# A change to a kernel

A Trainium2 kernel in raw Bass. Each change is traced through the code before it is run; then its result is given, and at the end why.

## The inputs

From the reference program:

~~~python
D_MODEL = 1024
BATCH = 1
SEQ = 1024
DEPTH = 2
GLA_HEADS = 4
GLA_DK = 64
GLA_DV = 128
GLA_GATE_RANK = 16
GLA_TAU = 16.0
GLA_CHUNK = 64
MLA_HEADS = 4
MLA_NOPE = 128
MLA_ROPE = 64
MLA_V = 128
MLA_Q_RANK = 256
MLA_KV_RANK = 128
ROPE_THETA = 10000.0
ATTN_BLOCK = 128
D_GLA = GLA_HEADS * GLA_DV
D_MLA = MLA_HEADS * MLA_V
D_MIX = D_GLA + D_MLA
D_FF = 4 * D_MODEL
N_MOD = 6
RMS_EPS = 1e-6
IN_SIZES = (GLA_HEADS * GLA_DK, GLA_HEADS * GLA_DK, D_GLA, D_GLA, GLA_GATE_RANK,
            MLA_Q_RANK, MLA_KV_RANK, MLA_ROPE)
D_IN = sum(IN_SIZES)
DEPTH_2 = 1
HEAD_DIM = 64
D_ATTN = D_MODEL // 2
N_HEADS = D_ATTN // HEAD_DIM
DILATED_GROUPS = ((128, 1), (512, 4), (2048, 16))
N_GROUPS = len(DILATED_GROUPS)
N_QKV = 3 * N_GROUPS * N_HEADS * HEAD_DIM
D_HYENA = D_MODEL // 2
HYENA_ORDER = 2
FILTER_EMB = 33
FILTER_WIDTH = 64
DECAY_TARGET = 1e-2
FAST_DECAY_PCT = 0.3
SLOW_DECAY_PCT = 1.5
N_IN = N_QKV + D_ATTN + 3 * D_HYENA + D_HYENA + 2 * D_MODEL
LN_EPS = 1e-5
def setup_inputs(seed=0):
    out = dict(first_inputs(seed))
    for name, value in second_inputs(seed + 1).items():
        if name != "x":
            out[name + "_2"] = value
    return out
def setup_inputs(seed=0):
    import zlib
    import numpy as np
    out = dict(_drawn_inputs(seed))
    spreads = {}
    factors = {'gla_out_norm': 7.305,
     'q_a_norm': 8.0,
     'kv_a_norm': 8.0,
     'q_norm_nope': 8.0,
     'k_norm_nope': 8.0,
     'q_norm_rope': 8.0,
     'k_norm_rope': 8.0,
     'b_ada_2': 54.908,
     'b_in_2': 64.0,
     'conv_b_2': 64.0,
     'filt_freq_2': 13.216,
     'filt_bias_2': 25.211,
     'w_proj_attn_2': 10.452,
     'b_out_2': 64.0,
     'ln_b_2': 5.907,
     'filt_b2_2': 2.941,
     'filt_b3_2': 4.241}
    for name, (base, spread) in spreads.items():
        noise = np.random.default_rng([zlib.crc32(name.encode()), seed]).standard_normal(out[name].shape)
        drawn = base * np.exp(spread * noise) if base else spread * noise
        out[name] = __import__('jax').numpy.asarray(drawn.astype(out[name].dtype))
    for name, factor in factors.items():
        out[name] = (out[name] * factor).astype(out[name].dtype)
    return out
~~~

## The kernel

This version passes the check below. Parts that the changes do not touch are left out, as marked.

~~~python
import math
from contextlib import ExitStack
from dataclasses import dataclass
import numpy as np
import concourse.bass as bass
from concourse import mybir
from concourse.alu_op_type import AluOpType as ALU
F = mybir.dt.float32
R = mybir.dt.float32r
I32 = mybir.dt.int32
U8 = mybir.dt.uint8
ACT = mybir.ActivationFunctionType
AX = mybir.AxisListType
P = 128
HP = 64
S = 1024
HS = 512
# ... lines 18 to 28 left out
HALF = (slice(0, HS), slice(HS, S))
# ... lines 30 to 33 left out
    at = 0
# ... lines 35 to 59 left out
NVEC = vec_layout()
# ... lines 61 to 63 left out
        self.sem, self.n, self.at = sem, 0, {}
        Signal.every.append(self)
    def next(self, *event, by=1):
        self.n += by
        self.at[event] = self.n
        return self.sem, by
# ... lines 70 to 83 left out
def in_order(*parts):
    live = [[next(p), i, p] for i, p in enumerate(parts)]
    while live:
        first = min(live, key=lambda x: x[:2])
        first[0] = next(first[2], None)
        if first[0] is None:
            live.remove(first)
TILE = 11.3
FILTERS = 23.0
# ... lines 93 to 101 left out
def first_tile(at, step=2.4):
    return lambda k: at + step * k
def second_tile(at, step=2.4):
# ... lines 105 to 209 left out
def weight_places():
# ... lines 211 to 213 left out
    place, before, last = [], [], [None, None]
    n = 0
    for j, (key, _) in enumerate(WEIGHTS):
        if key in spare:
            place.append(spare[key])
            before.append(None)
        else:
            place.append(n % 2)
            before.append(last[n % 2])
# ... lines 223 to 225 left out
PLACE, BEFORE = weight_places()
class Memory:
    def __init__(self, nc, top):
        def sb(ctx, name, shape, dt=F):
            return ctx.enter_context(nc.sbuf_tensor(name, shape, dt))
        self.PS = top.enter_context(nc.psum_tensor("PS", [P, 8, HS], F))
        self.X = sb(top, "X", [P, 8, S])
# ... lines 233 to 238 stand in the diff
        self.ident, self.ones, self.onesbd, self.rotm = (self.const[:, i, :] for i in range(4))
        self.negm = sb(top, "negm", [P, P])
        self.lmask = sb(top, "lmask", [P, 8, P], U8)
        self.cond = sb(top, "cond", [P, S])
        self.mod = sb(top, "mod", [P, 120])
        self.mod1 = sb(top, "mod1", [P, 16])
        self.rstat = sb(top, "rstat", [P, 24])
        self.col = sb(top, "col", [P, 3])
        with ExitStack() as c:
            self.hst = sb(c, "hst", [P, S], R)
            self.wph = sb(c, "wph", [P, 2, 2, HS], R)
            self.wpl = sb(c, "wpl", [P, 2, 2, HS], R)
            with ExitStack() as c2:
                self.feat = sb(c2, "feat", [33, S])
                self.h12 = sb(c2, "h12", [P, HS])
# ... lines 254 to 272 left out
        with ExitStack() as mix:
            with ExitStack() as c:
                self.QK = sb(c, "QK", [P, 4, S])
                self.VT = sb(c, "VT", [P, 8, HS])
            self.wol = [sb(mix, "wol0", [P, 4, S], R), sb(mix, "wol1", [P, 4, S], R)]
# ... lines 278 to 281 left out
            with ExitStack() as c:
                hi, lo = sb(c, "hi1", [P, 8, S], R), sb(c, "lo1", [P, 8, S], R)
                self.norm1 = (hi, lo, self.QK, flat[:, 0:S])
                self.rang, self.rk = flat[:, S:S + HS], flat[:, S + HS:2 * S]
                self.rr = self.VT[:, 4:8, :]
                self.vf = sb(c, "vf", [P, 2, S])
                self.qd = sb(c, "qd", [P, S])
                self.kdT = sb(c, "kdT", [P, 7, P])
# ... lines 290 to 295 stand in the diff
                self.wkv = self.VT[:, 6:8, :].rearrange("p a b -> p (a b)")
                self.qp = sb(c, "qp", [P, 2, S])
                self.kp = sb(c, "kp", [P, S])
                self.rope = sb(c, "rope", [P, 2, S])
                self.pb = sb(c, "pb", [P, S + HS])
# ... lines 301 to 305 left out
                self.woh = sb(c, "woh", [P, 4, S], R)
                self.qx = [qx0, sb(c, "qx1", [P, S])]
            with ExitStack() as c:
                sb(c, "gap2", [P, 42, P * 2])
                self.wxh = sb(c, "wxh", [P, 3, S], R)
                self.wxl = sb(c, "wxl", [P, 3, S], R)
# ... lines 312 to 363 left out
def build(nc, D, out):
    Signal.every.clear()
    top = ExitStack()
    with top:
# ... lines 368 to 370 left out
        PS, X, raw, WH, WL, QK, VT = m.PS, m.X, m.raw, m.WH, m.WL, m.QK, m.VT
        ident, ones, vecs, mod, mod1 = m.ident, m.ones, m.vecs, m.mod, m.mod1
# ... lines 373 to 383 left out
        CONST, VECS = signal("const_loaded"), signal("vecs_loaded")
# ... lines 385 to 406 left out
        ML_PE, ML_ACT, ML_DVE = signal("mla_pe"), signal("mla_act"), signal("mla_dve")
# ... lines 408 to 419 left out
        CB_IN = [signal("spectrum_loaded_0"), signal("spectrum_loaded_1")]
        R_IN = [signal("gates_loaded_0"), signal("gates_loaded_1")]
        MG_PE, MG_ACT, MG_DVE = signal("merge_pe"), signal("merge_act"), signal("merge_dve")
        XB_IN, XB2_IN = signal("x_back"), [signal("x_back_2_0"), signal("x_back_2_1")]
        FO_ACT, FO_DVE = signal("wout2_act"), signal("wout2_dve")
        FN_ACT, FN_DVE, OUT = signal("final_act"), signal("final_dve"), signal("out_stored")
        SPARE = m.const[:, :, :].rearrange("p a b -> p (a b)")
        def spare_pe(pe, b, n, x=SPARE):
            for _ in range(n):
                pe.matmul(bank[b], x[:, 0:P], x, start=True, stop=True)
        def spare_norm_pe(pe):
            yield FIRST_BLOCKS - 0.8
            spare_pe(pe, 4, 2)
        def source(key):
            if key[0] == "wout":
                _, l, part, two = key
                return D["wout"][l, 2 * two:2 * two + 2, :, HS * part:HS * part + HS].rearrange("m p k -> p m k")
# ... lines 437 to 445 left out
        def table_low(j):
            key = WEIGHTS[j][0]
            src = D["dft"][1, key[1] * 4 + key[2]] if key[0] == "dft" else D["idft"][1, key[1]]
# ... lines 449 to 451 left out
        PLACES = [(WH[:, i, :], WL[:, i, :]) for i in range(2)] + [(m.wxh[:, i, :], m.wxl[:, i, :]) for i in range(3)]
# ... lines 453 to 469 left out
        def weights_sp(sp):
            for j, (key, _) in enumerate(WEIGHTS):
# ... lines 472 to 476 left out
                sp.dma_start(halves(to) if key[0] == "wout" else to, source(key)).then_inc(*W_RAW[j % 2].next(j, by=16))
                if is_table(j):
                    to, src = table_low(j)
# ... lines 480 to 482 left out
                    sp.dma_start(to[:, :], src).then_inc(*W_RAW[j % 2].next(j, by=16))
        def weights_act(act):
            for j in range(len(WEIGHTS)):
# ... lines 486 to 488 left out
                act.activation(PLACES[PLACE[j]][0], raw[:, j % 2, :], ACT.Copy).then_inc(*W_HI.next(j))
                if is_table(j):
                    act.activation(PLACES[PLACE[j]][1], table_low(j)[0][:, :], ACT.Copy).then_inc(*W_TABLE.next(j))
        def weights_dve(dve):
            for j in range(len(WEIGHTS)):
# ... lines 494 to 497 left out
                high, low = PLACES[PLACE[j]]
                dve.tensor_tensor(low, raw[:, j % 2, :], high.bitcast(F), ALU.subtract).then_inc(*W_LO.next(j))
        def weight_tile(j, k=8):
            return tuple(w.rearrange("p (k m) -> p k m", k=k) for w in PLACES[PLACE[j]])
        def ada_pool(pool):
            for k, (w, j, at) in enumerate(ADA):
# ... lines 504 to 510 left out
                if k == 104:
                    pool.wait_ge(*ADA_DOT[103])
                    pool.dma_start(m.cond[:, :], D["c_2"].partition_broadcast(P)).then_inc(*COND2_IN.next(0, by=16))
# ... lines 514 to 517 left out
                src = D["w_ada"][w, j] if w < 2 else D["w_ada_2"][j] if w == 2 else D["down_rows" if w == 3 else "out_rows"][j]
                pool.dma_start(m.adab[:, k % 2, :], src).then_inc(*ADA_IN[k % 2].next(k, by=16))
# ... lines 520 to 554 left out
        def gate_row_dve(dve, x):
            gate, ready, place, _, _, _ = gate_row(x)
            for hf in range(2):
# ... lines 558 to 561 left out
                for n in range(4):
                    dve.tensor_scalar(place[:, n * P:(n + 1) * P], ident, gate[:, 4 * hf + n:4 * hf + n + 1], None, ALU.mult).then_inc(
                        *GR_DVE.next("diagonal", x, hf))
        def gate_row_pe(pe, x):
            _, _, place, banks, _, _ = gate_row(x)
            for hf in range(2):
                yield gate_row_at(x) + 1.6 + 3.5 * hf
                pe.wait_ge(*GR_DVE["diagonal", x, hf])
                pe.matmul(bank[banks[hf]], ones[:, :], place, start=True, stop=True).then_inc(*GR_PE.next("row", x, hf))
        def gate_row_act(act, x):
            _, _, _, banks, to, free = gate_row(x)
            for hf in range(2):
# ... lines 574 to 576 left out
                act.activation(to[:, HALF[hf]], bank[banks[hf]], ACT.Copy).then_inc(*GR_ACT.next("row", x, hf))
        def setup_sp(sp):
            yield 0.0
            sp.dma_start(m.feat[:, :], D["feat"]).then_inc(*FE_FIRST.next(0, by=16))
            sp.dma_start(m.fw1[:, :], D["fw1"]).then_inc(*FE_FIRST.next(0, by=16))
            sp.dma_start(vecs[:, :], D["vecs"]).then_inc(*VECS.next(0, by=16))
            sp.dma_start(m.cond[:, :], D["c"].partition_broadcast(P)).then_inc(*COND_IN.next(0, by=16))
            sp.dma_start(m.fw2[:, :], D["fw2"]).then_inc(*FE_IN.next(0, by=16))
            sp.dma_start(m.fw3[:, :], D["fw3"]).then_inc(*FE_IN.next(0, by=16))
            sp.dma_start(m.w4[:, :, :, :].rearrange("p a b c -> p (a b c)"), D["fw4"]).then_inc(*W4_IN.next(0, by=16))
            for dst, name in ((ident, "ident"), (ones, "ones"), (m.onesbd, "onesbd"), (m.rotm, "rotm"), (m.negm, "negm")):
                sp.dma_start(dst[:, :], D[name]).then_inc(*CONST.next(0, by=16))
            sp.dma_start(m.fso[0:1, 0, :, :], D["fbias"]).then_inc(*FBIAS_IN.next(0, by=16))
            yield 2.0
            sp.dma_start(m.lmask[:, :, :], D["lmask"]).then_inc(*LM_IN.next(0, by=16))
            for nt in range(8):
                sp.dma_start(m.dec[:, nt, :], D["decay"][nt]).then_inc(*DEC_IN.next(0, by=16))
            for i in range(8):
                sp.dma_start(X[:, i, :], D["xT"][i * P:(i + 1) * P, :]).then_inc(*X_IN.next(0, by=16))
        def setup_pool(pool):
            yield 0.0
            pool.memset(m.ft[:, 0, :], 1.0).then_inc(*FE_POOL.next("ones"))
# ... lines 599 to 604 left out
        def feature_angle(dve, event, x, k, r):
            dve.wait_ge(*FE_DVE.now())
            for n, c in enumerate((C1, C2)):
# ... lines 608 to 611 left out
        def setup_dve(dve):
# ... lines 613 to 630 left out
            dve.wait_ge(*CONST[0])
            feature_low(dve, 1)
        def feature_low(dve, hf):
            rows = slice(64, P)
            dve.wait_ge(*FE_ACT["high", hf])
            dve.tensor_tensor(m.hst[rows, HALF[hf]], m.h3[rows, HALF[hf]], m.hst[rows, HALF[hf]].bitcast(F),
                              ALU.subtract).then_inc(*FE_DVE.next("low", hf))
# ... lines 638 to 641 left out
        def setup_weights_dve(dve):
            for cs in range(2):
# ... lines 644 to 646 left out
                for o in range(2):
                    dve.tensor_tensor(m.wpm[:, cs, o, :], m.w4[:, o, 0, :], m.w4[:, o, 1, :],
                                      ALU.subtract if cs else ALU.add).then_inc(*WPM.next("sum", cs, o))
            for cs in range(2):
                yield (21.5, 38.9)[cs]
                for o in range(2):
                    dve.wait_ge(*FE_ACT["weights", cs, o])
                    dve.tensor_tensor(m.wpl[:, cs, o, :], m.wpm[:, cs, o, :], m.wph[:, cs, o, :].bitcast(F),
                                      ALU.subtract).then_inc(*WPM.next("low", cs, o))
# ... lines 656 to 667 left out
        def setup_act(act):
# ... lines 669 to 673 left out
            for i in range(2):
                yield 12.0 + 7 * i
                act.wait_ge(*FE_DVE["angle", i])
                act.activation(m.h12[:, :], m.fred[:, 1, 0:HS], ACT.Sin, bias=0.0).then_inc(*FE_ACT.next(i))
            for hf in range(2):
# ... lines 679 to 682 left out
                act.activation(m.hst[:, HALF[hf]], m.h3[:, HALF[hf]], ACT.Copy).then_inc(*FE_ACT.next("high", hf))
        def setup_weights_act(act):
            for cs in range(2):
                yield (14.0, 22.5)[cs]
                for o in range(2):
                    act.wait_ge(*WPM["sum", cs, o])
                    act.activation(m.wph[:, cs, o, :], m.wpm[:, cs, o, :], ACT.Copy).then_inc(*FE_ACT.next("weights", cs, o))
        def setup_pe(pe):
            yield 0.0
            early = m.ft[:, 0, :]
            rows = [slice(0, 64), slice(64, P)]
            pe.wait_ge(*FE_POOL["ones"])
            spare_pe(pe, 7, 1, early)
            pe.wait_ge(*FE_FIRST[0])
            for hf in range(2):
                mm = pe.matmul(PS[rows[hf], 0, :], m.fw1[:, :], m.feat[:, HALF[hf]], start=True, stop=True)
            mm.then_inc(*FE_PE.next(0))
            spare_pe(pe, 7, 4, early)
            yield 13.0
            pe.wait_ge(*FE_IN[0])
            pe.wait_ge(*FE_ACT[0])
            for hf in range(2):
                mm = pe.matmul(PS[rows[hf], 1, :], m.fw2[rows[hf], :], m.h12[rows[hf], :], start=True, stop=True)
            mm.then_inc(*FE_PE.next(1))
            spare_pe(pe, 7, 4, early)
            yield 20.5
            pe.wait_ge(*FE_ACT[1])
            for hf in range(2):
                pe.matmul(bank[2 + hf], m.fw3[rows[hf], :], m.h12[rows[hf], :], start=True, stop=True).then_inc(
                    *FE_PE.next(2, hf))
            spare_pe(pe, 7, 4, early)
# ... lines 714 to 716 left out
        def filters_pe(pe):
            for cs, nt, at in FILTER_TICKS:
                yield FILTERS + 12 + at
                par, n4 = nt // 4, nt % 4
                if cs == 0 and nt == 0:
                    pe.wait_ge(*CONST[0])
                    pe.wait_ge(*W4_IN[0])
                    pe.wait_ge(*FE_ACT[2, 0])
                    for o in range(2):
                        pe.matmul(PS[0:1, o, :], m.h3[R64, 0:1], m.w4[R64, o, 0, :], start=True,
                                  stop=True).then_inc(*FI_PE.next("middle", o))
                if cs == 0 and nt in (0, 2):
                    pe.wait_ge(*FE_DVE["low", nt // 2])
                for o in range(2):
                    if nt == 0:
                        pe.wait_ge(*WPM["low", cs, o])
                    if nt > 1 or cs:
                        pe.wait_ge(*FI_DVE["value", (cs, nt - 2, o) if nt > 1 else (0, 6 + nt, o)])
                    tokens = slice(par + 256 * n4, par + 256 * n4 + 255, 2)
                    pe.matmul(filter_bank(nt, o), m.hst[:, tokens], m.wph[:, cs, o, :], start=True, stop=False)
                    pe.matmul(filter_bank(nt, o), m.hst[:, tokens], m.wpl[:, cs, o, :], start=False, stop=True).then_inc(
                        *FI_PE.next(cs, nt, o))
        def filters_dve(dve):
            for cs, nt, at in FILTER_TICKS:
# ... lines 741 to 743 left out
                for o in range(2):
                    s = (2 * nt + o) % 4
                    dve.wait_ge(*FI_PE[cs, nt, o])
                    if 16 * cs + 2 * nt + o > 3:
                        was = (cs, nt - 2, o) if nt > 1 else (0, nt + 6, o)
                        dve.wait_ge(*FI_ACT["high", was])
# ... lines 750 to 782 left out
        def filter_spectra_pe(pe):
            for cs in range(2):
                for mt in range(4):
                    j = TILE_OF["dft", cs, mt][0]
                    wh, wl = weight_tile(j)
                    for nt in range(8):
                        yield filter_tick(cs, mt, nt)
                        par = nt // 4
                        if mt == 0:
                            pe.wait_ge(*FI_DVE["low", (cs, nt, 0)])
                            pe.wait_ge(*FI_POOL["low", (cs, nt, 1)])
                        if nt == 0:
                            pe.wait_ge(*W_TABLE[j])
                        if nt % 4 == 0 and (cs or mt):
                            was = (cs, mt - 1) if mt else (0, 3)
                            pe.wait_ge(*(FI_DVE["sum", was, 1] if par else FI_ACT["even", was, 1]))
                        for w, r in ((wh, m.hh), (wh, m.hl), (wl, m.hh)):
                            for o in range(2):
                                mm = pe.matmul(bank[2 * o + par], w[:, nt, :], r[:, nt, o, :],
                                               start=nt % 4 == 0 and w is wh and r is m.hh,
                                               stop=nt % 4 == 3 and w is wl)
                        if cs == 0 and mt == 3 or nt in (3, 7):
                            mm.then_inc(*W_MM.next(j, nt))
                            W_MM.at[j,] = W_MM.n
# ... lines 807 to 873 left out
        FIRST_SUMS = FILTERS + 93.5
        FIRST_ROOTS = FILTERS + 94.5
        FIRST_BLOCKS = filter_tick(1, 3, 7) + 4.8
        def first_norm_pe(pe):
# ... lines 878 to 882 left out
        def first_norm_act(act):
# ... lines 884 to 954 left out
        def half_norm_pe(pe, l, part):
# ... lines 956 to 1004 left out
        def half_norm_act(act, l, part):
# ... lines 1006 to 1040 left out
        def gemm_by_halves_pe(pe, j, at, hi, lo, b, free, step=1.4):
# ... lines 1042 to 1053 left out
        def gemm_pe(pe, j, at, hi, lo, b, first, free, step=1.4):
# ... lines 1055 to 1091 left out
        def win_first_pe(pe, l):
# ... lines 1093 to 1101 left out
        def win_pe(pe, l):
# ... lines 1103 to 1119 left out
        def win_act(act, l):
# ... lines 1121 to 1186 left out
        def rope_act(act):
            for hf in range(2):
                for x in range(2):
                    yield rope_at(hf) + 6 + 0.5 * x
                    act.wait_ge(*RO_DVE["angle", hf, 1])
                    act.activation(m.rr[:, 2 * hf + x, :], m.rr[:, 2 * hf + x, :], ACT.Sin, bias=0.0).then_inc(
                        *RO_ACT.next(hf, x))
# ... lines 1194 to 1196 left out
        def mixer_table(act, l):
# ... lines 1198 to 1376 left out
        def gla_levels_pe(pe, l):
            for pr in range(2):
                q, k = QK[:, 2 * pr, :], QK[:, 2 * pr + 1, :]
                before = None
                for lv in [7] + list(range(7)):
                    lhs, rhs = (k, q) if lv == 7 else (LEVEL[:, lv % 2, :],) * 2
                    for g4 in range(2):
# ... lines 1384 to 1393 left out
                        for x in range(4):
                            c = slice((4 * g4 + x) * P, (4 * g4 + x + 1) * P)
                            for hd in range(2):
                                rows = slice(64 * hd, 64 * hd + 64)
# ... lines 1398 to 1451 left out
        def gla_exponents_dve(dve, l):
            for pr in range(2):
                for u in range(4):
                    hd, hf = divmod(u, 2)
                    a1, a2 = X[:, u % 2, HALF[0]], X[:, u % 2, HALF[1]]
                    yield unit_norm_at(l, pr) + ((5.8, 6.5, 14.8, 17.4) if pr else (5.8, 8.4, 14.8, 19.2))[u]
                    dve.wait_ge(*GL_ACT["spread", l, 4 * pr + u])
                    dve.scalar_tensor_tensor(out=a1, in0=m.vf[:, hd, HALF[hf]], scalar=0.0, in1=a1, op0=ALU.min,
                                             op1=ALU.subtract).then_inc(*DVE_OWN.next())
                    dve.wait_ge(*DVE_OWN.now())
                    dve.scalar_tensor_tensor(out=a2, in0=a2, scalar=-0.5, in1=a1, op0=ALU.mult, op1=ALU.add).then_inc(
# ... lines 1463 to 1479 left out
        def gla_outputs_act(act, l):
            for pr in range(2):
                for hd in range(2):
                    for g4 in range(2):
                        yield out_at(l, pr) + 4.4 * (2 * hd + g4) + 3.7
                        act.wait_ge(*GL_PE["out", l, pr, hd, g4])
                        act.activation(QK[:, 2 * pr + hd, HALF[g4]], bank[2 if g4 else 7], ACT.Copy).then_inc(
                            *GL_ACT.next("out", l, pr, hd, g4))
        def gla_squares_act(act, l):
            for pr in range(2):
                for u in range(4):
                    hd, hf = divmod(u, 2)
                    a1 = X[:, u % 2, HALF[0]]
# ... lines 1493 to 1498 left out
                    act.activation(a1, QK[:, 2 * pr + hd, HALF[hf]], ACT.Square, bias=0.0).then_inc(
                        *GL_ACT.next("square", l, 4 * pr + u))
        def gla_spread_act(act, l):
            for pr in range(2):
                for u in range(4):
                    hd, hf = divmod(u, 2)
                    a1, a2 = X[:, u % 2, HALF[0]], X[:, u % 2, HALF[1]]
# ... lines 1506 to 1508 left out
                    act.activation(a1, m.vf[:, hd, HALF[hf]], ACT.Abs, bias=0.0).then_inc(*ACT_OWN.next())
                    act.wait_ge(*ACT_OWN.now())
                    act.activation(a1, a1, ACT.Exp, bias=0.0, scale=-1.0).then_inc(*ACT_OWN.next())
# ... lines 1512 to 1515 left out
                    act.activation(a1, a1, ACT.Ln, bias=1.0).then_inc(*GL_ACT.next("spread", l, 4 * pr + u))
# ... lines 1517 to 1544 left out
        def mla_units(l):
# ... lines 1546 to 1581 left out
            for hf in range(2):
                tq.append(put(2 * hf, "norm", hf, src=mq, dst=mq, gain=[vc(f"q_a{l}", i) for i in range(2)], mat=ones, n=256,
                              rows=P, after=None))
# ... lines 1585 to 1605 left out
        def unit_done(l, u):
            sig = ML_ACT if u.kind in ("project", "values") else ML_DVE
            return sig["done", l, u.lane, u.i]
        def bank_left(l, u):
            if u.kind == "newton":
                return ML_DVE["read", l, u.lane, u.i]
            return ML_ACT["rstd", l, u.lane, u.i] if u.kind == "norm" else unit_done(l, u)
        def scratch_left(l, units, i):
            had = [u for u in units[:i] if u.kind in ("norm", "newton", "rotate")]
            return had[-1] if had else None
# ... lines 1616 to 1621 stand in the diff
            sp.dma_start(m.wkv[:, :], D["w_kv_up"][l]).then_inc(*ML_WKV.next(l, by=16))
            yield mixer_at(l) - 0.5
            sp.wait_ge(*W_MM[TILE_OF["win", l, 3][0]])
            sp.dma_start(m.wq[:, :, :], D["w_q_up"][l]).then_inc(*ML_W.next(l, by=16))
            if l == 0:
                sp.wait_ge(*RO_OUT[1])
            for x in range(2):
                sp.dma_start(m.rope[:, x, :], D["sp_rope"][x]).then_inc(*ML_ROPE.next(l, by=16))
        def mla_pe(pe, l, lane):
            units = mla_units(l)[0][lane]
            b = 3 + lane
            for u in units:
                yield u.at + (1 if u.kind in ("norm", "newton") else 0)
                if u.kind in ("copy", "exchange"):
                    continue
                if u.i:
                    pe.wait_ge(*bank_left(l, units[u.i - 1 - (units[u.i - 1].kind in ("copy", "exchange"))]))
# ... lines 1639 to 1644 stand in the diff
                                       stop=x == len(u.src) - 1)
                elif u.kind == "project":
                    pe.wait_ge(*unit_done(l, u.after))
                    pe.wait_ge(*(ML_WKV if len(u.w) == 1 else ML_W)[l])
                    for x, (w, r) in enumerate(zip(u.w, u.rhs)):
                        mm = pe.matmul(bank[b], w, r[:, HALF[u.hf]], start=x == 0, stop=x == len(u.w) - 1)
                elif u.kind == "rotate":
                    pe.wait_ge(*unit_done(l, u.after))
                    mm = pe.matmul(PS[0:u.rows, b, :], m.rotm[0:u.rows, 0:u.rows], u.src[0:u.rows, HALF[u.hf]],
                                   start=True, stop=True)
                else:
                    pe.wait_ge(*unit_done(l, u.after))
                    for x in range(4):
                        ch = 4 * u.hf + x
                        mm = pe.matmul(PS[:, b, x * P:(x + 1) * P], m.mkv[:, ch * P:(ch + 1) * P],
                                       m.wkv[:, HS + u.head * P:HS + (u.head + 1) * P], start=True, stop=True)
                mm.then_inc(*ML_PE.next(l, lane, u.i))
# ... lines 1662 to 1664 left out
        def mla_act(act, l, lane):
# ... lines 1666 to 1668 left out
            for u in units:
                yield u.at + (0 if u.kind in ("norm", "newton") else 0.6 if u.kind == "values" and (u.head, u.hf) == (1, 0) else 1.8)
                if u.kind in ("norm", "newton"):
                    if u.after is not None:
                        act.wait_ge(*unit_done(l, u.after))
                    elif u.rows == 64:
# ... lines 1675 to 1681 left out
                    was = scratch_left(l, units, u.i)
                    if was:
                        act.wait_ge(*unit_done(l, was))
                    elif lane == 3:
# ... lines 1686 to 1691 stand in the diff
                    act.wait_ge(*ML_PE[l, lane, u.i])
                    act.activation(a1, PS[0:u.rows, b, :], ACT.Ln, bias=m.col[0:u.rows, 0:1], scale=1.0 / u.n).then_inc(
                        *ACT_OWN.next())
                    act.wait_ge(*ACT_OWN.now())
                    act.activation(a1, a1, ACT.Exp, bias=0.0, scale=-0.5).then_inc(*ML_ACT.next("rstd", l, lane, u.i))
                    if u.kind == "newton":
                        act.wait_ge(*ML_ACT.now())
                        act.activation(a2, a1, ACT.Square, bias=0.0).then_inc(*ML_ACT.next("again", l, lane, u.i))
                elif u.kind == "project":
                    act.wait_ge(*ML_PE[l, lane, u.i])
                    head_left(act, l, u.head)
                    act.activation(u.dst[:, HALF[u.hf]], bank[b], ACT.Copy).then_inc(*ML_ACT.next("done", l, lane, u.i))
                elif u.kind == "values":
                    act.wait_ge(*ML_PE[l, lane, u.i])
                    head_left(act, l, u.head)
                    act.activation(m.vt[:, u.head % 2, 4 * u.hf:4 * u.hf + 4, :], by_block(bank[b], 4), ACT.Copy).then_inc(
                        *ML_ACT.next("done", l, lane, u.i))
        def mla_dve(dve, l, lane):
            units = mla_units(l)[0][lane]
            b = 3 + lane
            s1, s2 = SCRATCH[lane]
# ... lines 1713 to 1718 stand in the diff
                        dve.scalar_tensor_tensor(out=a2, in0=PS[0:u.rows, b, :], scalar=EPS * u.n, in1=a2, op0=ALU.add,
                                                 op1=ALU.mult).then_inc(*ML_DVE.next("read", l, lane, u.i))
                        dve.wait_ge(*ML_DVE.now())
                        dve.tensor_scalar(a2, a2, -0.5 / u.n, 1.5, ALU.mult, ALU.add).then_inc(*DVE_OWN.next())
                        dve.wait_ge(*DVE_OWN.now())
                        dve.tensor_tensor(a1, a1, a2, ALU.mult).then_inc(*DVE_OWN.next())
                        dve.wait_ge(*DVE_OWN.now())
                    else:
                        dve.wait_ge(*ML_ACT["rstd", l, lane, u.i])
                    for d, x, g in zip(u.dst, u.src, u.gain):
                        step = dve.scalar_tensor_tensor(out=d[0:u.rows, HALF[u.hf]], in0=x[0:u.rows, HALF[u.hf]], scalar=g,
                                                        in1=a1, op0=ALU.mult, op1=ALU.mult)
                    step.then_inc(*ML_DVE.next("done", l, lane, u.i))
                elif u.kind == "rotate":
                    yield u.at + 1
                    x, to = u.src[0:u.rows, HALF[u.hf]], u.dst[0:u.rows, HALF[u.hf]]
                    dve.wait_ge(*ML_PE[l, lane, u.i])
                    dve.wait_ge(*ML_ROPE[l])
                    dve.tensor_tensor(a2, PS[0:u.rows, b, :], m.rope[0:u.rows, 0, HALF[u.hf]], ALU.mult)
                    dve.tensor_tensor(to, x, m.rope[0:u.rows, 1, HALF[u.hf]], ALU.mult).then_inc(*DVE_OWN.next())
                    dve.wait_ge(*DVE_OWN.now())
                    dve.tensor_tensor(to, to, a2, ALU.add).then_inc(*ML_DVE.next("done", l, lane, u.i))
                elif u.kind == "exchange":
# ... lines 1742 to 1744 left out
                    dve.tensor_copy(u.dst[0:64, HALF[u.hf]], u.src[64:128, HALF[u.hf]]).then_inc(
# ... lines 1746 to 1820 left out
        def attend_dve(dve, l, h, qb):
# ... lines 1822 to 1826 left out
            dve.tensor_tensor(s[:, qb * P:w], s[:, qb * P:w], m.negm[:, :], ALU.add).then_inc(*DVE_OWN.next())
# ... lines 1828 to 1838 left out
            if large:
# ... lines 1840 to 1843 left out
                dve.tensor_copy(m.pT[:, 4:qb + 1, :], by_block(PS[:, 1, 0:(qb - 3) * P], qb - 3)).then_inc(
                    *AT_DVE.next("turned", l, h, qb))
        def attend_act(act, l, h, qb):
# ... lines 1847 to 1860 left out
            act.activation(m.pT[:, x0:x0 + n, :], by_block(PS[:, 0 if large else 2, 0:n * P], n), ACT.Copy).then_inc(
# ... lines 1862 to 1864 left out
            act.activation(OM[:, h, qb * P:(qb + 1) * P], PS[:, 7 if large else 1, 0:P], ACT.Copy).then_inc(
# ... lines 1866 to 1869 left out
        def wout_sp(sp, l):
# ... lines 1871 to 1873 left out
            for i in (4, 5, 6, 7):
                sp.dma_start(X[:, i, :], D["sp_x"][i]).then_inc(*XB_IN.next(l, by=16))
            yield unit_norm_at(l, 1)
            sp.wait_ge(*GL_PE["out", l, 1, 1, 1])
            for i in (2, 3):
                sp.dma_start(X[:, i, :], D["sp_x"][i]).then_inc(*XB_IN.next(l, by=16))
# ... lines 1880 to 1966 left out
        def wout_sums_dve(dve, l):
            for part in range(2):
                for x in range(16):
# ... lines 1970 to 1977 left out
                    rows = X[:, n, HALF[hf]]
# ... lines 1979 to 2154 left out
        QB = [m.qb0[:, :], X2[:, 0, :]]
# ... lines 2156 to 2158 left out
        MB = [X[:, 3 + g, :] for g in range(3)]
        LB, DN = X[:, 6, :], X[:, 7, :]
# ... lines 2161 to 2177 left out
        def project_act(act):
            for p, tile in enumerate(PROJECTED):
# ... lines 2180 to 2183 left out
                for hf in range(2):
                    yield project_end(p, hf) + 0.1 + 0.2 * hf
                    act.wait_ge(*half_done(TILE_OF["win2", tile][0], hf))
                    if tile < 56:
# ... lines 2188 to 2193 left out
                        dst = (QB[u % 2], m.kb[u % 2][:, 64:64 + S], m.vb[:, 64:64 + S])[n]
# ... lines 2195 to 2293 left out
        def dilated_spread_pe(pe):
            for u in range(12):
                for q in range(-1, 3 if u % 3 == 2 else 0):
# ... lines 2297 to 2303 left out
                    src = LB if q >= 0 else MB[u % 3]
# ... lines 2305 to 2447 left out
        def dilated_spread_act(act):
            for u in range(12):
                g = u % 3
                for q in range(-1, 3 if g == 2 else 0):
# ... lines 2452 to 2459 left out
                    dst = LB if q >= 0 else MB[g]
# ... lines 2461 to 2496 left out
        def rest_dve(dve):
            for n in range(20):
# ... lines 2499 to 2506 left out
                if 4 <= n < 16:
                    j = n - 4
                    pad = m.pad[:, n % 2, :]
                    dst = X[:, j, :] if j < 8 else X2[:, j - 8, :]
# ... lines 2511 to 2521 left out
                dst = Yb[:, n, :] if n < 4 else X2[:, n - 16, :]
# ... lines 2523 to 2844 left out
        def wout2_sp(sp):
            for i in range(8):
# ... lines 2847 to 2851 left out
                sp.dma_start(X[:, i, :], D["sp_x"][i]).then_inc(*XB2_IN[i // 4].next(0, by=16))
# ... lines 2853 to 2887 left out
        def wout2_dve(dve):
# ... lines 2889 to 2894 left out
            for n in range(8):
# ... lines 2896 to 2899 left out
                dve.tensor_tensor(X[:, n, :], X[:, n, :], MEAN, ALU.subtract).then_inc(*FO_DVE.next("shifted", n))
# ... lines 2901 to 2921 left out
        def last_norm_pe(pe):
            for hf in range(2):
# ... lines 2924 to 2927 left out
                pe.matmul(bank[hf], ones[:, :], MERGED_SUM[:, HALF[hf]], start=True, stop=True).then_inc(
# ... lines 2929 to 2935 left out
        def last_norm_act(act):
            for hf in range(2):
                yield wout2_at(1) + 1.0 + 0.1 * hf
                act.wait_ge(*LS_PE["mean", hf])
                act.activation(MEAN[:, HALF[hf]], bank[hf], ACT.Copy, scale=1.0 / S).then_inc(*LS_ACT.next("mean", hf))
            for n in range(7):
# ... lines 2942 to 2948 left out
                act.activation(SQUARE if n else SQUARES, X[:, n, :], ACT.Square, bias=0.0).then_inc(*LS_ACT.next("square", n))
            yield ends_at(0) - 4
            act.preload_act_table_set(EXPLN)
            for hf in range(2):
# ... lines 2953 to 2955 left out
                act.activation(LAST[:, HALF[hf]], X[:, 7, HALF[hf]], ACT.Square, bias=0.0).then_inc(*LS_ACT.next("square", 7, hf))
# ... lines 2957 to 2962 left out
                act.activation(m.ftmp[:, 0, HALF[hf]], y, ACT.Square, bias=0.0).then_inc(*LS_ACT.next("again", hf))
        def last_norm_dve(dve):
            for n in range(1, 7):
                yield wout2_end(n, 1) + 3.2
                dve.wait_ge(*LS_ACT["square", n])
# ... lines 2968 to 2982 left out
        def final_dve(dve):
            for hf in range(2):
                for i in range(8):
# ... lines 2986 to 2988 left out
                    dve.wait_ge(*LS_ACT[("square", i, hf) if i == 7 else ("square", i)])
# ... lines 2990 to 2997 left out
        def final_sp(sp):
            for hf in range(2):
                for i in range(8):
                    yield final_at(hf, i) + 1.8
                    sp.wait_ge(*FN_ACT[i, hf])
                    sp.dma_start(out[i * P:(i + 1) * P, HALF[hf]], X[:, i, HALF[hf]]).then_inc(*OUT.next(0, by=16))
            sp.wait_ge(*OUT[0])
        def per_layer(part, engine):
            return [part(engine, l) for l in range(DEPTH)]
        def sp_program(sp):
            in_order(weights_sp(sp), setup_sp(sp), filter_spectra_sp(sp), rope_sp(sp), *per_layer(win_sp, sp),
                     *per_layer(gla_sp, sp), *per_layer(mla_sp, sp), *per_layer(wout_sp, sp),
                     second_sp(sp), project_sp(sp), merge_sp(sp), wout2_sp(sp), final_sp(sp))
        def blocks(part, engine):
            return [part(engine, l, h, qb) for l in range(DEPTH) for h in range(4) for qb in range(8)]
        def lanes(part, engine):
            return [part(engine, l, lane) for l in range(DEPTH) for lane in range(4)]
# ... lines 3015 to 3021 stand in the diff
                     project_first_pe(pe), project_pe(pe), dilated_values_pe(pe), dilated_pe(pe), dilated_spread_pe(pe), rest_pe(pe), turned_pe(pe), spectrum_pe(pe), inverse_pe(pe),
                     merge_pe(pe), wout2_pe(pe), last_norm_pe(pe))
        def dve_program(dve):
            in_order(weights_dve(dve), ada_dve(dve), setup_dve(dve), setup_weights_dve(dve), setup_cond_dve(dve), filters_dve(dve), filter_spectra_dve(dve),
                     first_squares_dve(dve), *norms(first_norm_dve, half_norm_dve, dve), *per_layer(win_dve, dve), rope_dve(dve),
                     *per_layer(gla_decays_dve, dve), *per_layer(gla_levels_dve, dve), *per_layer(gla_states_dve, dve), *per_layer(gla_exponents_dve, dve),
                     *per_layer(gla_normed_dve, dve), *lanes(mla_dve, dve),
                     *blocks(attend_dve, dve), *per_layer(wout_dve, dve), *per_layer(wout_sums_dve, dve), *per_layer(mlp_dve, dve), *per_layer(last_group_dve, dve), shift_dve(dve), *[gate_row_dve(dve, x) for x in range(2)],
                     dilated_dve(dve), dilated_sums_dve(dve), rest_dve(dve), turned_dve(dve), spectrum_dve(dve), product_dve(dve),
# ... lines 3031 to 3037 stand in the diff
                     project_act(act), dilated_values_act(act), dilated_act(act), dilated_spread_act(act), rest_act(act), turned_act(act),
                     spectrum_act(act), inverse_act(act), merge_act(act), merged_act(act), wout2_act(act), last_norm_act(act), final_act(act))
        def pool_program(pool):
            in_order(ada_pool(pool), setup_pool(pool), filters_pool(pool), *per_layer(gla_pool, pool), product_pool(pool))
# ... lines 3042 to 3054 left out
def two_parts(table):
    part, power = np.frexp(table)
    high = np.ldexp(np.round(part * 2048) / 2048, power)
# ... lines 3058 to 3154 left out
        win.append(tiles(np.concatenate([m, kv, q, gq, gk, gv, go], axis=1)))
# ... lines 3156 to 3175 left out
def kernel(**inputs):
# ... lines 3177 to 3180 left out
    arrays, D = {}, {}
    for name, a in arrange(x).items():
        a = np.ascontiguousarray(a)
        arrays[f"in_{name}"] = a
        D[name] = nc.dram_tensor(f"in_{name}", a.shape, mybir.dt.from_np(a.dtype), kind="ExternalInput").ap()
    for name, shape in SCRATCH.items():
        D[name] = nc.dram_tensor(name, shape, F, kind="Internal").ap()
# ... lines 3188 to 3191 left out
~~~

## The check

Each version is built for the chip and then run in the instruction-level simulator with its race detector on. The run must end, and the outputs must be finite and agree with the reference within bounds. A version can fail by a data race, a semaphore race, a deadlock, NaN or inf, wrong values, a read of memory that it has not written, or a refusal by the build. The simulator fills memory that was never written with NaN and refuses most reads of bytes that still belong to an earlier tile. The race detector takes semaphore waits and drains, with what follows from them, as order. Queue order serves between TensorE's matmuls and transposes, except in the row-tile case below; on another engine it does not order a compute instruction's write after an earlier compute instruction's read, whatever the distance. It also counts as data races, when nothing orders them, two engines on one PSUM bank and 32-partition quadrant, reads included; two matmuls from different row tiles of one tiling mode into one bank and quadrant; and two Pool instructions in which different Q7 cores both read or both write the same 16 partitions, the cores being counted from each operand's start partition. A wait on an engine's compute instruction covers its earlier compute instructions. Most reads of SBUF or PSUM bytes last written under another tensor's name are refused, padding included.

## Change 1, to the kernel above

~~~diff
--- before.py
+++ after.py
@@ -233,6 +233,10 @@
         self.raw = sb(top, "raw", [P, 2, S])
         self.WH = sb(top, "WH", [P, 2, S], R)
         self.WL = sb(top, "WL", [P, 2, S], R)
+        with ExitStack() as c:
+            self.adab_r = sb(c, "adab_r", [P, 2, S], R)
+            sb(c, "gap3", [P, NVEC])
+            self.const_r = sb(c, "const_r", [P, 4, P], R)
         self.adab = sb(top, "adab", [P, 2, S])
         self.vecs = sb(top, "vecs", [P, NVEC])
         self.const = sb(top, "const", [P, 4, P])
@@ -290,6 +294,11 @@
                 self.st = sb(c, "st", [P, 7, P])
                 self.wg = sb(c, "wg", [P, 256])
                 self.el = sb(c, "el", [P, 8])
+            with ExitStack() as c:
+                sb(c, "gap5", [P, 9, S])
+                sb(c, "gap6", [P, HS])
+                self.pb_r = sb(c, "pb_r", [P, S + HS], R)
+                self.pT_r = sb(c, "pT_r", [P, 12, P], R)
             with ExitStack() as c:
                 self.wq = sb(c, "wq", [P, 2, 768])
                 qx0 = sb(c, "qx0", [P, S])
@@ -1616,6 +1625,15 @@
         SCRATCH = [(m.t1[:, HALF[0]], m.t2[:, HALF[0]]), (m.t1[:, HALF[1]], m.t2[:, HALF[1]]),
                    (m.pb[:, 0:HS], m.pb[:, HS:S])]
         SCRATCH.append(tuple(m.pT[:, 4 * x:4 * x + 4, :].rearrange("p a b -> p (a b)") for x in range(2)))
+        SPLIT = [(m.adab_r[:, 0, HALF[x]], m.adab_r[:, 1, HALF[x]]) for x in range(2)] + [(m.pb_r[:, 0:HS], m.pb_r[:, HS:S])]
+        SPLIT.append(tuple(m.pT_r[:, 4 * x:4 * x + 4, :].rearrange("p a b -> p (a b)") for x in range(2)))
+        def ones_act(act):
+            yield 50.0
+            act.wait_ge(*CONST[0])
+            act.activation(m.const_r[:, 1:3, :], m.const[:, 1:3, :], ACT.Copy).then_inc(*ML_ACT.next("ones"))
+        def ones_pe(pe):
+            yield FIRST_SUMS - 0.1
+            pe.wait_ge(*ML_ACT["ones"])
         def mla_sp(sp, l):
             yield out_at(l, 1) + 18
             sp.wait_ge(*GL_PE["out", l, 1, 1, 1])
@@ -1639,6 +1657,13 @@
                 else:
                     pe.wait_ge(*GL_DVE["picked", l, 1, 6, 1])
                 if u.kind in ("norm", "newton"):
+                    if len(u.src) == 1:
+                        pe.wait_ge(*ML_DVE["rest", l, lane, u.i])
+                        mat = m.const_r[0:u.rows, 2 if u.mat is m.onesbd else 1, 0:u.rows]
+                        for x, a in enumerate(SPLIT[lane]):
+                            mm = pe.matmul(PS[0:u.rows, b, :], mat, a[0:u.rows, :], start=x == 0, stop=x == 1)
+                        mm.then_inc(*ML_PE.next(l, lane, u.i))
+                        continue
                     pe.wait_ge(*ML_ACT["square", l, lane, u.i])
                     for x, a in enumerate(SCRATCH[lane][:len(u.src)]):
                         mm = pe.matmul(PS[0:u.rows, b, :], u.mat[0:u.rows, 0:u.rows], a[0:u.rows, :], start=x == 0,
@@ -1686,6 +1711,8 @@
                         act.wait_ge(*W_MM[TILE_OF["win", l, 3][0]])
                     for x, a in zip(u.src, (s1, s2)):
                         sq = act.activation(a[0:u.rows, :], x[0:u.rows, HALF[u.hf]], ACT.Square, bias=0.0)
+                    if len(u.src) == 1:
+                        sq = act.activation(SPLIT[lane][1][0:u.rows, :], u.src[0][0:u.rows, HALF[u.hf]], ACT.Square, bias=0.0)
                     sq.then_inc(*ML_ACT.next("square", l, lane, u.i))
                     yield u.at + 2
                     a1, a2 = s1[0:u.rows, :], s2[0:u.rows, :]
@@ -1713,6 +1740,12 @@
             for u in units:
                 a1, a2 = s1[0:u.rows, :], s2[0:u.rows, :]
                 if u.kind in ("norm", "newton"):
+                    if len(u.src) == 1:
+                        yield u.at + 0.9
+                        dve.wait_ge(*ML_ACT["square", l, lane, u.i])
+                        high, low = SPLIT[lane][1][0:u.rows, :], SPLIT[lane][0][0:u.rows, :]
+                        dve.tensor_tensor(low, a1, high.bitcast(F), ALU.subtract).then_inc(
+                            *ML_DVE.next("rest", l, lane, u.i))
                     yield u.at + (4 if u.kind == "norm" else 5.4 if u.late else 4.5)
                     if u.kind == "newton":
                         dve.wait_ge(*ML_ACT["again", l, lane, u.i])
@@ -3015,7 +3048,7 @@
         def norms(first, by_halves, engine):
             return [first(engine)] + [by_halves(engine, l, x) for l, x in ((0, 1), (1, 0), (1, 1), (2, 0))]
         def pe_program(pe):
-            in_order(setup_pe(pe), filters_pe(pe), filter_spectra_pe(pe), *norms(first_norm_pe, half_norm_pe, pe), spare_norm_pe(pe), *per_layer(win_first_pe, pe), *per_layer(win_pe, pe),
+            in_order(setup_pe(pe), filters_pe(pe), filter_spectra_pe(pe), ones_pe(pe), *norms(first_norm_pe, half_norm_pe, pe), spare_norm_pe(pe), *per_layer(win_first_pe, pe), *per_layer(win_pe, pe),
                      *per_layer(win_values_pe, pe), *per_layer(gla_decays_pe, pe), *per_layer(gla_levels_pe, pe),
                      *per_layer(gla_outputs_pe, pe), *lanes(mla_pe, pe),
                      *blocks(attend_pe, pe), *per_layer(wout_pe, pe), *per_layer(mlp_first_pe, pe), *per_layer(mlp_pe, pe), *per_layer(last_group_pe, pe), shift_pe(pe), *[gate_row_pe(pe, x) for x in range(2)],
@@ -3031,7 +3064,7 @@
                      spread_inverse_dve(dve), inverse_dve(dve), merge_dve(dve), merged_dve(dve), wout2_dve(dve), merged_sum_dve(dve), last_norm_dve(dve), final_dve(dve))
         def act_program(act):
             in_order(weights_act(act), setup_act(act), setup_weights_act(act), filters_act(act), filter_spectra_act(act), first_squares_act(act),
-                     *norms(first_norm_act, half_norm_act, act), *per_layer(win_act, act), rope_act(act), *per_layer(mixer_table, act),
+                     ones_act(act), *norms(first_norm_act, half_norm_act, act), *per_layer(win_act, act), rope_act(act), *per_layer(mixer_table, act),
                      *per_layer(gla_decays_act, act), *per_layer(gla_outputs_act, act), *per_layer(gla_squares_act, act),
                      *per_layer(gla_spread_act, act), *per_layer(gla_gates_act, act), *lanes(mla_act, act),
                      *blocks(attend_act, act), *per_layer(wout_act, act), *per_layer(mlp_act, act), *per_layer(last_group_act, act), shift_act(act), *[gate_row_act(act, x) for x in range(2)],
~~~

### Trace

1. Hunks in order.
- Hunk 1: a closed scope declares `adab_r` [P,2,S] R, `gap3` [P,NVEC], `const_r` [P,4,P] R just before `adab`, `vecs`, `const`.
- Hunk 2: a closed scope declares `gap5` [P,9,S], `gap6` [P,HS], `pb_r` [P,S+HS] R, `pT_r` [P,12,P] R just before the scope holding `wq` to `pb`.
- Hunk 3: `SPLIT` per lane; `ones_act` copies `const[:,1:3,:]` into `const_r[:,1:3,:]`, signal `ML_ACT["ones"]`; `ones_pe` waits on it.
- Hunk 4: single-source norm units run two float32r matmuls into bank `3+lane`, after `ML_DVE["rest"]`.
- Hunk 5: a second Square into `SPLIT[lane][1]`.
- Hunk 6: DVE writes `low` into `SPLIT[lane][0]`, signal `ML_DVE["rest"]`.
- Hunks 7 and 8: `ones_pe` and `ones_act` join the programs.

2. Where do the hunk 1 tensors lie? The scope closes, and the next three allocations start at the freed address with equal sizes per partition. `adab_r` and `adab` are 2·1024·4 = 8192 bytes. `gap3` and `vecs` are 4·NVEC bytes. `const_r` and `const` are 4·128·4 = 2048 bytes. The existing `gap2` uses the same device to place `wxh`. So `adab_r` covers `adab`, and `const_r` covers `const` byte for byte, under a different tensor name. Nothing is added to the space total.

3. Where do the hunk 2 tensors lie? The gaps come to 9·4096 + 2048 = 38912 bytes. The following scope holds `wq` 2·768·4 = 6144, `qx0` 4096, `qp` 8192, `kp` 4096, `rope` 8192, which sum to 30720. The difference is 38912 − 30720 = 8192, two rows of S. The lines between `qx0` and `wkv` are not printed, so those 8192 bytes cannot be named. If they exist, `pb_r` (6144 bytes) lies on `pb` and `pT_r` on `pT`. The scope totals 38912 + 6144 + 6144 = 51200 bytes, small beside `hi1` and `lo1` (65536) in the sibling scope.

4. Who writes `const`, and under which name? `setup_sp` loads `ident, ones, onesbd, rotm` by DMA into `self.const[:, i, :]`, signal `CONST`. `ones_act` at 50.0 has `act.wait_ge(*CONST[0])`, which orders its read after the five DMAs. It then runs `act.activation(m.const_r[:, 1:3, :], m.const[:, 1:3, :], ACT.Copy)`. Rows 1 and 2 are bytes 512 to 1535 of each partition. After this instruction those bytes were last written under the name `const_r`. `ones` is `const[:, 1, :]` and `onesbd` is `const[:, 2, :]`, and hunk 3 does not rebind either.

5. Is `const` row 1 or 2 read under its old name after that write? The readers, against the PE order:
- `setup_pe` calls `spare_pe(pe, 7, n, early)` with `early = m.ft[:, 0, :]`; it does not touch `const`.
- `ones_pe` is keyed at `FIRST_SUMS - 0.1` = 23.0 + 93.5 − 0.1 = 116.4 and waits on `ML_ACT["ones"]`. Every PE instruction with a later key starts after the copy has completed.
- `spare_norm_pe` yields `FIRST_BLOCKS - 0.8` and calls `spare_pe(pe, 4, 2)` with `x=SPARE`. `SPARE` is `m.const[:, :, :]` flattened, and `pe.matmul(bank[b], x[:, 0:P], x, ...)` reads all 512 columns, rows 1 and 2 among them. Its key depends on `filter_tick`, which is left out.
- `mla_pe` keeps the two-source path. The unit `put(2 * hf, "norm", hf, src=mq, ..., gain=[... range(2)], mat=ones, n=256` has two gains and n=256, and reads `u.mat[0:u.rows, 0:u.rows]`, that is `const[:, 1, :]`.
- `gate_row_pe`: `pe.matmul(bank[banks[hf]], ones[:, :], place, ...)`.
- `last_norm_pe`: `pe.matmul(bank[hf], ones[:, :], MERGED_SUM[:, HALF[hf]], ...)`, at the end of the program.

No printed line writes `const` again after setup. The check refuses most reads of bytes last written under another tensor's name. These reads are ordered after the copy by the `ones_pe` wait, so they are not races; each reads under `const` bytes last written under `const_r`. The printed lines of `gate_row_pe` and `last_norm_pe` make this certain. The bodies of `first_norm_pe` and `half_norm_pe` are left out.

6. Does the copy race with an earlier reader? Before 116.4 the printed PE parts are `setup_pe`, `filters_pe` and `filter_spectra_pe`. Their operands are `ft`, `fw1` to `fw3`, `feat`, `h12`, `h3`, `w4`, `hst`, `wph`, `wpl`, weight tiles, `hh` and `hl`. None is `ones` or `onesbd`. `gate_row_dve` reads `ident`, row 0, which the copy leaves alone. The copy's read and write cover the same addresses element for element within one instruction. The values 0.0 and 1.0 survive rounding to float32r.

7. Can `ML_ACT["ones"]` deadlock? ACT reaches `ones_act` at key 50.0, needing `CONST` from SP at key 0.0. PE waits at 116.4. ACT work before 50.0 waits on PE work keyed before it, as `FE_PE` and `FI_PE` show. The increment is the first on `ML_ACT`, value 1; later events are looked up by name, so all shift by one together. No cycle forms.

8. The split, lane 2, one single-source unit. `SCRATCH[2]` is (`pb[:, 0:HS]`, `pb[:, HS:S]`) and `SPLIT[2]` the same columns of `pb_r`.
- ACT at `u.at`: Square into `s1` under `pb`, then Square into `pb_r[:, HS:S]`, carrying `"square"`. A wait on it covers the earlier Square.
- DVE at `u.at + 0.9`: waits `"square"`, reads `a1` under `pb` and `high.bitcast(F)` under `pb_r`, writes `pb_r[:, 0:HS]` in place. Names match their writers, and both inputs start at partition 0.
- PE at `u.at + 1`: waits `"rest"`, accumulates low (start) and high (stop) under `pb_r`, with `mat` under `const_r`, written in step 4.
- ACT at `u.at + 2`: waits `ML_PE`, writes `a1` under `pb`, then reads it; for newton it writes `a2` before DVE reads it.

The chain holds on names and on order. Lane 3 is the same on `pT` and `pT_r`.

9. Lanes 0 and 1. `SCRATCH` uses `t1` and `t2`; `SPLIT` uses `adab_r`. The definitions of `t1` and `t2` are left out. `ada_pool` writes `m.adab[:, k % 2, :]` by DMA before each use, which restores the name `adab`. The waits that keep those DMAs apart from the lanes are left out, so a race there is not shown, and it would fall in the mixer, after 116.4.

10. Legality. Both matmul operands are R. They are written by an ACT activation and a DVE subtract, as `hst`, `wph` and `wpl` are. The output is 512 fp32 columns, one bank. The shapes are `[rows, rows]` against `[rows, 512]`. Whether the build objects to a plain float32 matmul reading bytes also declared float32r, the Trainium skill does not say.

11. Weighing. Step 5 is certain on every schedule: the wait in `ones_pe` puts each later read of `ones` after the write under `const_r`, and nothing rewrites rows 1 and 2 under `const`. The first such read is likely at the first norm or in `spare_norm_pe`, and at the latest in the printed later matmuls. The `adab` race of step 9 is only possible. The run is expected to stop on a refused read of bytes belonging to another tensor.

Verdict before the run: it reads memory that it has not written, or goes out of bounds (chance of passing: 17 in 100).

### Result

The version read memory that it had not written, or went out of bounds.

~~~text
RuntimeError: Attempt to read data for sbuf tensor const (id: 15) accessed memory that's potentially conflicting with
  - const_r (line 230, 
~~~

## Trying a fix

Step 5 found it: the message pairs `const` with `const_r`, and its tail is cut. Later reads need `const_r`, including `SPARE`; viewing it as F needs no space. Likewise `gap5`: printed tensors before `pb` total 30720 bytes, so it needs seven rows.

~~~diff
--- before.py
+++ after.py
@@ -241,5 +241,6 @@
         self.vecs = sb(top, "vecs", [P, NVEC])
         self.const = sb(top, "const", [P, 4, P])
-        self.ident, self.ones, self.onesbd, self.rotm = (self.const[:, i, :] for i in range(4))
+        self.ident, self.rotm = self.const[:, 0, :], self.const[:, 3, :]
+        self.ones, self.onesbd = (self.const_r[:, i, :].bitcast(F) for i in (1, 2))
         self.negm = sb(top, "negm", [P, P])
         self.lmask = sb(top, "lmask", [P, 8, P], U8)
@@ -296,5 +297,5 @@
                 self.el = sb(c, "el", [P, 8])
             with ExitStack() as c:
-                sb(c, "gap5", [P, 9, S])
+                sb(c, "gap5", [P, 7, S])
                 sb(c, "gap6", [P, HS])
                 self.pb_r = sb(c, "pb_r", [P, S + HS], R)
@@ -433,8 +434,8 @@
         FO_ACT, FO_DVE = signal("wout2_act"), signal("wout2_dve")
         FN_ACT, FN_DVE, OUT = signal("final_act"), signal("final_dve"), signal("out_stored")
-        SPARE = m.const[:, :, :].rearrange("p a b -> p (a b)")
+        SPARE = ident
         def spare_pe(pe, b, n, x=SPARE):
             for _ in range(n):
-                pe.matmul(bank[b], x[:, 0:P], x, start=True, stop=True)
+                pe.matmul(bank[b][:, 0:x.shape[1]], x[:, 0:P], x, start=True, stop=True)
         def spare_norm_pe(pe):
             yield FIRST_BLOCKS - 0.8
@@ -594,5 +595,5 @@
             sp.dma_start(m.fw3[:, :], D["fw3"]).then_inc(*FE_IN.next(0, by=16))
             sp.dma_start(m.w4[:, :, :, :].rearrange("p a b c -> p (a b c)"), D["fw4"]).then_inc(*W4_IN.next(0, by=16))
-            for dst, name in ((ident, "ident"), (ones, "ones"), (m.onesbd, "onesbd"), (m.rotm, "rotm"), (m.negm, "negm")):
+            for dst, name in ((ident, "ident"), (m.const[:, 1, :], "ones"), (m.const[:, 2, :], "onesbd"), (m.rotm, "rotm"), (m.negm, "negm")):
                 sp.dma_start(dst[:, :], D[name]).then_inc(*CONST.next(0, by=16))
             sp.dma_start(m.fso[0:1, 0, :, :], D["fbias"]).then_inc(*FBIAS_IN.next(0, by=16))
~~~

The DMAs still fill `const`; the copy and every later `ones` or `onesbd` read use `const_r`, ordered by `ones_pe`. `SPARE` then reads only row 0. `pb_r` now meets `pb`, while `pT_r` meets `pT` only if `pT` follows `pb`, which is likely but not printed. A hidden earlier reader of `ones`, or another use of `SPARE` at 512 columns, remains possible. The space total does not grow. The odds are about even. Chance of passing: 50 in 100.

The patched version passed the check.

The run confirms that the name conflict is gone; the patched version was not run on a chip. The `ones` and `onesbd` reads reach the same bytes as before, so for them the patch only quiets the check. It gives up width: a default spare matmul covers 128 columns, not 512. "Later reads need `const_r`, including `SPARE`" is false for `SPARE`: all 512 columns under `const_r` would take in rows 0 and 3, last written under `const`, and the patch reads row 0 under `const` instead. "so it needs seven rows" is unproven: seven places `pb_r` on `pb`, but nothing printed shows that it must lie there, and `pT_r` rests on a guess. Separate bytes for `const_r` would have left rows 1 and 2 readable under `const`; whether 2048 more bytes per partition fit is not shown.

## Why change 1 failed

The deciding rule is the check's own: most reads of SBUF or PSUM bytes last written under another tensor's name are refused, as this one of `const` was. In the original kernel the DMA under `const` was the only printed writer of these rows, which protected their readers.

Likely only the checker objects to these reads: by the code the copy is in place, ordered by `CONST[0]` and `ML_ACT["ones"]`, and `high.bitcast(F)` shows float32r bytes read as float32. The matrix contents are left out, and a chip was not run.

The trace in hindsight. Step 5 decided it, on steps 2 and 4. Step 3 is false: "The lines between `qx0` and `wkv` are not printed". In the printed kernel no line lies between them: `wkv` follows `qx0` directly. `pb` spans 30720 to 36864 from the scope start; in the failing version `pb_r` starts at 38912, past the end of `pb`, and which tensors lie there depends on lines that are left out. Step 8's "writes `pb_r[:, 0:HS]` in place" is therefore false: `a1` lies at 30720. Steps 7 and 9 rested on left-out lines, as did step 6's values 0.0 and 1.0 and step 8's claim for lane 3, since the place of `pT` is not printed. The patched version moves `pb_r` to 30720 and keeps the `adab_r` overlap of step 9, and the simulator reported no race there. The failing version built, which settles step 10's doubt for the build.

To carry over. When a change declares a second tensor over the bytes of an existing one and writes through it, list every later reader of those bytes, old views such as `ones` and `SPARE` included, and check that each uses the name of the last writer.
